# A change to a kernel

A Trainium2 kernel in raw Bass. Each change is traced through the code before it is run; then its result is given, and at the end why.

## The inputs

From the reference program:

~~~python
D_MODEL = 2048
BATCH = 1
SEQ = 1024
DEPTH = 1
DEC_BATCH = 1
DEC_SEQ = 64
PAST_LEN = 256
CHUNK = 64
E_POOL = 1024
N_POOL_GROUPS = 4
POOL_GROUP = E_POOL // N_POOL_GROUPS
POOL_WINDOWS = (2, 4, 8, 16)
POOL_BUF = max(POOL_WINDOWS) - 1
E_CONV = 1024
CONV_WIDTH = 3
CONV_BUF = CONV_WIDTH - 1
SPLIT_SIZES = (E_POOL, E_POOL, E_CONV, E_CONV, E_CONV, E_CONV, D_MODEL, D_MODEL)
IN_COLS = sum(SPLIT_SIZES)
SPLIT_IDX = tuple(int(i) for i in np.cumsum(SPLIT_SIZES)[:-1])
EPS = 1e-6
kernel_name = 'hybrid_pool_shortconv_gated_stream_step'
_drawn_inputs = setup_inputs
def setup_inputs(seed: int = 0) -> dict:
    key = jax.random.key(seed)
    ks = jax.random.split(key, 14)
    f32 = jnp.float32
    return {
        'x_prompt': jax.random.normal(ks[0], (BATCH, SEQ, D_MODEL), f32),
        'x_sample': jax.random.normal(ks[1], (DEC_BATCH, DEC_SEQ, D_MODEL), f32),
        'state_pool': jax.random.normal(ks[2], (DEPTH, DEC_BATCH, POOL_BUF, E_POOL), f32),
        'state_conv': jax.random.normal(ks[3], (DEPTH, DEC_BATCH, CONV_BUF, E_CONV), f32),
        'norm_g': 1.0 + 0.02 * jax.random.normal(ks[4], (DEPTH, D_MODEL), f32),
        'w_in': jax.random.normal(ks[5], (DEPTH, D_MODEL, IN_COLS), f32) * D_MODEL ** -0.5,
        'b_gate': 0.02 * jax.random.normal(ks[6], (DEPTH, 2 * D_MODEL), f32),
        'w_pool_mix': jax.random.normal(ks[7], (DEPTH, N_POOL_GROUPS, POOL_GROUP, POOL_GROUP), f32) * POOL_GROUP ** -0.5,
        'pool_scale': 1.0 + 0.02 * jax.random.normal(ks[8], (DEPTH, E_POOL), f32),
        'w_conv': jax.random.normal(ks[9], (DEPTH, CONV_WIDTH, E_CONV), f32) * CONV_WIDTH ** -0.5,
        'w_proj_pool': jax.random.normal(ks[10], (DEPTH, E_POOL, D_MODEL), f32) * E_POOL ** -0.5,
        'w_proj_conv': jax.random.normal(ks[11], (DEPTH, E_CONV, D_MODEL), f32) * E_CONV ** -0.5,
        'w_out': jax.random.normal(ks[12], (DEPTH, D_MODEL, D_MODEL), f32) * D_MODEL ** -0.5,
        'final_norm_g': 1.0 + 0.02 * jax.random.normal(ks[13], (D_MODEL,), f32),
    }
def setup_inputs(seed=0):
    import zlib
    import numpy as np
    out = dict(_drawn_inputs(seed))
    spreads = {}
    factors = {}
    for name, (base, spread) in spreads.items():
        noise = np.random.default_rng([zlib.crc32(name.encode()), seed]).standard_normal(out[name].shape)
        drawn = base * np.exp(spread * noise) if base else spread * noise
        out[name] = __import__('jax').numpy.asarray(drawn.astype(out[name].dtype))
    for name, factor in factors.items():
        out[name] = (out[name] * factor).astype(out[name].dtype)
    return out
~~~

## The kernel

This version passes the check below. Parts that the changes do not touch are left out, as marked.

~~~python
from contextlib import ExitStack
import concourse.bass as bass
from concourse import mybir
F32 = mybir.dt.float32
F32R = mybir.dt.float32r
ALU = mybir.AluOpType
ACT = mybir.ActivationFunctionType
P = 128
EPS = 1e-6
WINDOWS = (2, 4, 8, 16)
def bass_hybrid_stream_step(nc, x_prompt, x_sample, state_pool, state_conv, norm_g, w_in, b_gate,
                            w_pool_mix, pool_scale, w_conv, w_proj_pool, w_proj_conv, w_out,
                            final_norm_g, y_prompt, y_sample, new_pool_prompt, new_conv_prompt,
                            new_pool_sample, new_conv_sample):
    _, SEQ, D = x_prompt.shape
    DEC = x_sample.shape[1]
    E = w_proj_pool.shape[1]
    POOL_BUF = state_pool.shape[2]
    CONV_BUF = state_conv.shape[2]
    TAPS = w_conv.shape[1]
    GROUP = w_pool_mix.shape[2]
    HALO = POOL_BUF + CONV_BUF
    TOK = SEQ + DEC
    TH = TOK // 2
    HC = TH // 2
    A = 6 * P
    AH = A // 2
    B = TOK - A
    TT = -(-TOK // P)
    AT = A // P
    BT = -(-B // P)
    KD = D // P
    KE = E // P
    KQ = 4
    NG = E // GROUP
    R = 4
    assert KD == 4 * KQ and KE == 2 * KQ and NG == len(WINDOWS) and GROUP == 2 * P
    assert TH % 4 == 0 and TOK % P == DEC == BT * P - B
    NQ = 7
    TARGET = ((0, 0), (1, 1), (0, 1), (0, 1), (1, 1), (0, 0), (1, 0))
    XA, ZA, V, BG, CG, ZB, GA = (k * NG for k in range(7))
    GB = GA + 2 * NG
    ORDER, KIND = [], []
# ... lines 44 to 52 left out
    NOUT = D // (2 * P)
    H0, H1, YA, YB, M0, M1 = range(6)
    SIZES = (NIN, NIN, NOUT, NOUT, NOUT, NOUT)
    FIRST = [sum(SIZES[:ph]) for ph in range(7)]
    NP = FIRST[6]
    NS = NQ * NP
    CONV0 = 4 * NG
    GB0 = 8 * NG
    NB = D // P
    def phase(g):
        return max(ph for ph in range(6) if FIRST[ph] <= g)
    def is_partial(g):
        return phase(g) in (H1, M1)
# ... lines 66 to 76 left out
    def ring(g):
# ... lines 78 to 84 stand in the diff
    def is_kept(g):
        return g + 1 in (FIRST[H1], FIRST[M1])
    stored_after, n_stored = {}, [0, 0, 0]
    for g in range(FIRST[M1]):
        ph, j = phase(g), position(g)
# ... lines 90 to 94 left out
        stored_after[g] = n_stored[ring(g)]
    with ExitStack() as ctx:
        def sem(name):
            return ctx.enter_context(nc.semaphore(name))
        def tile(name, shape, dt=F32):
            return ctx.enter_context(nc.sbuf_tensor(name, [P, *shape], dt))
        OPS_B = NQ * KQ * 2 * TH * 4
        PB_B = 2 * TOK * 4
        XE_N = POOL_BUF + SEQ + POOL_BUF + DEC
        U_N = CONV_BUF + SEQ + CONV_BUF + DEC
        XE_B = -(-2 * XE_N * 4 // 32) * 32
        DS_B = 2 * 2 * HC * 4
        PB0 = OPS_B
        XE0 = PB0 + 3 * PB_B
        WS0 = XE0 + XE_B
        DS0 = WS0 + XE_B
# ... lines 111 to 115 left out
        def at(name, offset, shape, dt=F32):
            n = 4
            for k in shape:
                n *= k
            assert offset + n <= ARENA, name
            return nc.alloc_sbuf_tensor_at(name, [P, *shape], dt, offset=base + offset)
        ops = at("ops", 0, [NQ, KQ, 2, TH], F32R)
        ops_raw = [at(f"ops_raw{q}", q * KQ * 2 * TH * 4, [KQ, 2, TH]) for q in range(NQ)]
        pb = [at(f"pb{k}", PB0 + k * PB_B, [2, TOK]) for k in range(3)]
# ... lines 125 to 131 left out
        u = at("u", XE0, [2, U_N])
        zb_sig = at("zb_sig", XE0, [2, TOK])
        cv = at("cv", WS0, [2, U_N - CONV_BUF])
# ... lines 135 to 144 stand in the diff
        vec_rows = at("vec_rows", TT * D * 4 + KE * TOK * 4 + D * 4, [P])
        state_rows = at("state_rows", TT * D * 4 + KE * TOK * 4 + D * 4 + P * 4, [E])
        h0raw = at("h0raw", PB0, [KE, TOK])
# ... lines 148 to 168 left out
        ident = tile("ident", [P])
        NVEC = 2 * KD + KE + TAPS * KE
        vec = tile("vec", [NVEC])
        state = tile("state", [KE, HALO])
# ... lines 173 to 179 left out
        sums_a = tile("sums_a", [AT, NOUT])
        sums_b = tile("sums_b", [BT, NB])
        part = nc.dram_tensor("part", (NIN, P, 2 * TOK), F32, kind="Internal").ap()
# ... lines 183 to 192 stand in the diff
        flat = [b[:, :, :].rearrange("p b n -> p (b n)") for b in ps]
        def bank(s):
            g, q = divmod(s, NQ)
            chain, other, third = g % 2, 1 - g % 2, 2
# ... lines 197 to 211 left out
        def operand(ph):
            return (ops, ops_raw) if ph < M0 else (opm, opm_raw)
        V_B, V_S, V_W = 0, 2 * KD, 2 * KD + KE
# ... lines 215 to 221 left out
        def f32(a):
            return a.bitcast(F32)
        ident_made = sem("ident_made")
        const_set = sem("const_set")
        rows_landed = sem("rows_landed")
        setup_turned = sem("setup_turned")
        setup_copied = sem("setup_copied")
        g_landed = sem("g_landed")
        x_landed = [sem(f"x_landed{t}") for t in range(TT)]
# ... lines 231 to 233 left out
        x_scaled = sem("x_scaled")
# ... lines 235 to 240 stand in the diff
        s_made = sem("s_made")
        w_hi = sem("w_hi")
        w_lo = sem("w_lo")
        product_done = sem("product_done")
        act_drained = sem("act_drained")
        dve_drained = sem("dve_drained")
        ops_hi = sem("ops_hi")
        ops_lo = sem("ops_lo")
        ops_landed = [sem(f"ops_landed{k}") for k in range(NQ)]
        tb_landed = sem("tb_landed")
        tb_made = sem("tb_made")
        tb_stored = sem("tb_stored")
        pb_landed = [sem(f"pb_landed{k}") for k in range(3)]
        pb_stored = [sem(f"pb_stored{k}") for k in range(3)]
# ... lines 255 to 266 left out
        ya_made = sem("ya_made")
# ... lines 268 to 274 left out
        yb_made = sem("yb_made")
# ... lines 276 to 279 left out
        merged = sem("merged")
# ... lines 281 to 305 left out
        def weights_of(g, h):
            ph, j = phase(g), position(g)
# ... lines 308 to 315 stand in the diff
            return raw_pair(2 * g + h)[:, :, c * P:(c + 1) * P]
        def sb_of(g, q):
            return sb[:, (4 * g + q - 1) % 3, :].rearrange("p (kt c) -> p kt c", c=P)
        def prep_source(n):
            if n >= NS:
                cb, kq = divmod(n - NS, 4)
# ... lines 322 to 332 left out
        def x_rows(t):
            return x_prompt[0, t * P:(t + 1) * P, :] if t < SEQ // P else x_sample[0]
        def y_rows(t):
            return y_prompt[0, t * P:(t + 1) * P, :] if t < SEQ // P else y_sample[0]
# ... lines 337 to 358 stand in the diff
            stored_before[g] = seen[ring(g)]
            seen[ring(g)] = stored_after[g]
# ... lines 361 to 365 left out
        def where(kind, i):
            return FIRST[H1] + [j for j in range(NIN) if KIND[j] == kind][i]
        def wait_product_drained(eng, s):
            if s in act_count:
# ... lines 370 to 375 stand in the diff
                if m >= 2 * NP + 2 * NB:
# ... lines 377 to 392 left out
            def load_partial(g):
# ... lines 394 to 410 left out
                else:
# ... lines 412 to 415 left out
                    own = FIRST[M0] + j - 1
                    sp.wait_ge(pb_stored[ring(own)], stored_after[own])
# ... lines 418 to 449 stand in the diff
                    sp.wait_ge(pb_stored[2], stored_before_gates)
# ... lines 451 to 465 left out
            def load_mix(i):
# ... lines 467 to 470 left out
                sp.dma_start(mix_raw[:, :, :], w_pool_mix[0, i].rearrange("(kt p) d -> p kt d", p=P)) \
                    .then_inc(mix_landed, 16)
            def load_x_columns(j):
# ... lines 474 to 480 stand in the diff
                src = x_prompt[0, 0:A, j * 2 * P:(j + 1) * 2 * P].rearrange("(t p) c -> p t c", p=P)
                sp.dma_start(xcol[k][:, :, :], src).then_inc(xcol_landed[k], 16)
            def load_last_tokens(c):
                if c == 0:
                    for k in range(2):
                        sp.wait_ge(pb_stored[k], stored_before[FIRST[M0] + k])
# ... lines 487 to 493 stand in the diff
                sp.wait_ge(product_done, NS - NQ + 2)
                for t in range(BT):
                    sp.dma_start(res[0:rows(AT + t), t, :], x_rows(AT + t)).then_inc(res_landed, 16)
            def load_final(t):
                if t < 2:
                    for k in range(2):
                        sp.wait_ge(spilled[k], 16 * (NOUT // 2))
# ... lines 501 to 515 stand in the diff
            for s in range(NS):
                g, q = divmod(s, NQ)
# ... lines 518 to 526 left out
                if ph in (YA, YB) and q < 2:
                    load_gate((ph - YA) * NOUT + j, q)
                    if ph == YB:
# ... lines 530 to 541 stand in the diff
                    load_final_g()
# ... lines 543 to 557 left out
        def _(pool):
# ... lines 559 to 571 left out
            for t in range(TT):
                r = rows(t)
                pool.wait_ge(var_made, t + 1)
                nc.gpsimd.tensor_tensor(rstd[0:r, t:t + 1], var[0:r, t:t + 1], power[0:r, t:t + 1], ALU.pow) \
# ... lines 576 to 588 stand in the diff
                        wait_product_drained(pool, NQ * g + q)
            def store_pair(g):
                ph, j, k = phase(g), position(g), ring(g)
                if is_kept(g):
                    return
                if ph == H0:
                    whole_pair(g)
                    pool.dma_start(part[j], out_tile(g)[:, :, :].rearrange("p c t -> p (c t)")).then_inc(pb_stored[k], 16)
                if ph == H1 and KIND[j] == "gate":
# ... lines 598 to 624 stand in the diff
                    pool.dma_start(part_m[j], out_tile(g)[:, :, :].rearrange("p c t -> p (c t)")) \
                        .then_inc(pb_stored[k], 16)
                if ph == M1:
                    pool.wait_ge(summed, 2 * j + 2)
                    pool.dma_start(spill[:, j * 2 * P:(j + 1) * 2 * P].rearrange("(t p) c -> p t c", p=P),
                                   xcol[j % 2][:, :, :]).then_inc(spilled[j % 2], 16)
            def store_states():
                pool.wait_ge(states_copied, 1)
                r = 0
                for dst in (new_pool_prompt, new_pool_sample, new_conv_prompt, new_conv_sample):
                    n = dst.shape[2]
                    pool.dma_start(dst[0, 0], so[r:r + n, :]).then_inc(states_stored, 16)
                    r += n
# ... lines 638 to 654 stand in the diff
            for t in range(AT):
# ... lines 656 to 663 left out
        def _(pe):
            def product(s):
# ... lines 666 to 669 left out
                if j == 0:
# ... lines 671 to 677 stand in the diff
                    wait_product_drained(pe, s - 2 if g == FIRST[M0] else s - 5)
# ... lines 679 to 683 left out
                t, _ = operand(ph)
                for kt in range(KQ):
                    for w, half in ((hi, 0), (hi, 1), (lo, 0)):
                        for c in banks:
                            k = c - banks[0]
                            mm = nc.tensor.matmul(ps[b][:, c, 0:n], w[:, s % R, kt * P:(kt + 1) * P],
# ... lines 690 to 692 left out
                mm.then_inc(product_done, 1)
            def turn(t):
                r = rows(t)
# ... lines 696 to 705 stand in the diff
                    mm.then_inc(x_turned, 1)
# ... lines 707 to 733 left out
            def turn_last(cb):
# ... lines 735 to 738 left out
                for t in range(BT):
                    r = rows(AT + t)
                    mm = nc.tensor.transpose(flat[2 + cb % 2][0:r, t * P:(t + 1) * P],
# ... lines 742 to 754 stand in the diff
                ph, j = phase(g), g - FIRST[phase(g)]
                if ph == H1 and j < CONV0 and j % 4 == 3 and q >= 3:
# ... lines 757 to 785 left out
        def _(act):
# ... lines 787 to 797 left out
            def drain(s):
                g, q = divmod(s, NQ)
                if s not in act_count:
# ... lines 801 to 807 stand in the diff
                        act.wait_ge(ops_lo, NQ)
                act.wait_ge(product_done, s + 1)
                nc.scalar.copy(target(s), psum(s)).then_inc(act_drained, 1)
# ... lines 811 to 817 stand in the diff
                    act.wait_ge(h0_copied, TURNED_0)
                if o == 3:
                    act.wait_ge(h0_copied, TT)
# ... lines 821 to 832 left out
            def input_post(j, q):
# ... lines 834 to 845 left out
                if j < CONV0:
                    if r == 0 and q == 1:
# ... lines 848 to 854 stand in the diff
                    if r == 1 and q == 0:
                        act.wait_ge(dve_drained, dve_count[NQ * (FIRST[H1] + j - 1) + 6])
# ... lines 857 to 907 left out
            for t in range(0, TT, 2):
# ... lines 909 to 919 stand in the diff
                if t > 0:
                    act.wait_ge(row_squared, t)
# ... lines 922 to 933 stand in the diff
                if s > 0:
# ... lines 935 to 947 left out
                if ph == M1 and 2 <= j < 2 + KQ and q == 1:
                    c = j - 2
# ... lines 950 to 959 stand in the diff
                if kq == 0 and cb > 0:
                    act.wait_ge(product_done, n)
# ... lines 962 to 980 left out
        def _(dve):
# ... lines 982 to 1032 left out
                    nc.vector.tensor_tensor(target(s), target(s), psum(s), ALU.add).then_inc(dve_drained, 1)
# ... lines 1034 to 1045 stand in the diff
            def first_operand_lo(o):
                dve.wait_ge(ops_hi, o + 1)
                if o in (1, 2):
# ... lines 1049 to 1073 stand in the diff
                c, k = divmod(k, i + 2)
                if c == 0 and k == 0:
                    dve.wait_ge(halo_set, 2 * i + 2)
# ... lines 1077 to 1082 stand in the diff
                src = xe[:, c, :] if k == 0 else ws[:, (k - 1) % 2, :]
                if k > 0:
                    dve.wait_ge(window_step, steps[0])
                if k <= i:
                    nc.vector.tensor_tensor(ws[:, k % 2, 2 * n - 1:XE_N], src[:, 2 * n - 1:XE_N],
                                            src[:, n - 1:XE_N - n], ALU.add).then_inc(window_step, 1)
                    steps[0] += 1
                else:
                    head = src[:, POOL_BUF:2 * POOL_BUF]
                    nc.vector.tensor_tensor(head, head, ratio[:, i, :], ALU.mult).then_inc(window_step, 1)
                    steps[0] += 1
                    dve.wait_ge(window_step, steps[0])
                    dve.wait_ge(pool_tails, 2 * i + 2)
                    own = xe[:, c, POOL_BUF:XE_N]
                    nc.vector.scalar_tensor_tensor(own, src[:, POOL_BUF:XE_N], 1.0 / w, own, ALU.mult, ALU.subtract) \
                        .then_inc(diff_made, 1)
# ... lines 1099 to 1144 left out
            def conv_out(i, c):
# ... lines 1146 to 1151 left out
                each.then_inc(yb_made, 1)
# ... lines 1153 to 1160 stand in the diff
                            .then_inc(mix_w_lo, 1)
# ... lines 1162 to 1212 left out
            def scale_last(cb):
# ... lines 1214 to 1217 left out
                own = res[:, 0:BT - 1, cols]
                g = fin_g[:, cols].rearrange("p (a n) -> p a n", a=1).broadcast_to([P, BT - 1, P])
# ... lines 1220 to 1229 stand in the diff
                src = flat[(2 * t + 1) % 4].rearrange("p (k n) -> p k n", n=P)[:, :, 0:r]
                nc.vector.tensor_copy(h1raw[:, :, t * P:t * P + r], src).then_inc(h1_copied, 1)
# ... lines 1232 to 1238 left out
            for t in range(TT):
                r = rows(t)
                if t + 1 < TT:
                    variance(t + 1)
# ... lines 1243 to 1258 stand in the diff
                g, q = divmod(s, NQ)
                ph, j = phase(g), g - FIRST[phase(g)]
# ... lines 1261 to 1264 left out
                if g == 0 and q < 6:
                    first_operand_lo(q + 1)
                    if q in (0, 2):
# ... lines 1268 to 1275 stand in the diff
                    merge(g - 1, 1)
                if ph == M1 and j > 0 and q in (2, 3):
                    sum_columns(j - 1, q - 2)
                if ph == M1 and 2 <= j < 2 + KQ and q == 5:
                    c = j - 2
                    kts = slice(c * KQ, (c + 1) * KQ)
# ... lines 1282 to 1291 stand in the diff
                split_lo(n + R - 1)
                if cb == 0 and kq in (1, 2):
# ... lines 1294 to 1340 left out
    depth, _, pool_buf, e_pool = inputs['state_pool'].shape
# ... lines 1342 to 1345 left out
    for i, shape in enumerate(outs):
# ... lines 1347 to 1350 left out
~~~

## The check

Each version is built for the chip and then run in the instruction-level simulator with its race detector on. The run must end, and the outputs must be finite and agree with the reference within bounds. A version can fail by a data race, a semaphore race, a deadlock, NaN or inf, wrong values, a read of memory that it has not written, or a refusal by the build. The simulator fills memory that was never written with NaN and refuses most reads of bytes that still belong to an earlier tile.

## Change 1, to the kernel above

~~~diff
--- before.py
+++ after.py
@@ -78,7 +78,7 @@
         ph = phase(g)
         if ph in (H0, H1):
             return (g - (ph == H1)) % 3
-        return (g - FIRST[ph] + (ph == M1)) % 2
+        return (g - FIRST[ph] + (ph in (YA, YB, M1))) % 2
     def position(g):
         ph = phase(g)
         return (g - FIRST[ph] + (ph in (H0, M0))) % SIZES[ph]
@@ -135,10 +135,11 @@
         gate = [at(f"gate{c}", PB0 + 2 * PB_B + c * TOK * 4, [TOK]) for c in range(2)]
         ma = [at(f"ma{c}", DS0 + c * TOK * 4, [TOK]) for c in range(2)]
         so = at("so", DS0, [E])
-        tb_in = {ph: at(f"tb_in{ph}", XE0 if ph < M1 else WS0, [4, TH if ph < M0 else AH])
-                 for ph in (H1, YA, YB, M0, M1)}
-        tb_out = {ph: at(f"tb_out{ph}", WS0 if ph < M1 else DS0, [4, TH if ph < M0 else AH])
-                  for ph in (H1, YA, YB, M0, M1)}
+        tb_in = at("tb_in", XE0, [4, TH])
+        ts = {ph: at(f"ts{ph}", WS0, [4, TH if ph < M0 else AH]) for ph in (H1, YA, YB, M0, M1)}
+        waiting = {ph: [at(f"waiting{ph}_{k}", place, [KQ, TH if ph < M0 else AH]) for k, place in enumerate(places)]
+                   for ph, places in ((H1, (XE0, WS0)), (YA, (XE0, WS0)), (YB, (XE0, WS0)), (M0, (XE0,)),
+                                      (M1, (WS0, DS0)))}
         xn = at("xn", 0, [TT, D])
         h1raw = at("h1raw", TT * D * 4, [KE, TOK])
         gbc = at("gbc", TT * D * 4 + KE * TOK * 4, [D])
@@ -183,10 +184,8 @@
         part_m = nc.dram_tensor("part_m", (NOUT, P, 2 * A), F32, kind="Internal").ap()
         gates = nc.dram_tensor("gates", (4 * NG, P, 2, TOK), F32, kind="Internal").ap()
         part_a = nc.dram_tensor("part_a", (NOUT, P, 2, TOK), F32, kind="Internal").ap()
-        rawq = {ph: nc.dram_tensor(f"rawq{ph}", (P, 4, KQ, TH if ph < M0 else AH), F32, kind="Internal").ap()
-                for ph in (H1, YA, YB, M0, M1)}
-        sumq = {ph: nc.dram_tensor(f"sumq{ph}", (P, 4, KQ, TH if ph < M0 else AH), F32, kind="Internal").ap()
-                for ph in (H1, YA, YB, M0, M1)}
+        opq = {ph: nc.dram_tensor(f"opq{ph}", (P, 8, KQ, TH if ph < M0 else AH), F32, kind="Internal").ap()
+               for ph in (H1, YA, YB, M0, M1)}
         raw_b = nc.dram_tensor("raw_b", (P, KD, B), F32, kind="Internal").ap()
         spill = nc.dram_tensor("spill", (A, D), F32, kind="Internal").ap()
         ps = [ctx.enter_context(nc.psum_tensor(f"ps{b}", [P, 2, 512], F32)) for b in range(4)]
@@ -235,6 +234,7 @@
         x_turned = sem("x_turned")
         h0_copied = sem("h0_copied")
         h1_copied = sem("h1_copied")
+        h1_shared = sem("h1_shared")
         h1_stored = sem("h1_stored")
         t_made = sem("t_made")
         raw_landed = [sem(f"raw_landed{k}") for k in range(3)]
@@ -308,8 +308,7 @@
             w, k0, c = {H0: lambda: (w_in, 0, ORDER[j]), H1: lambda: (w_in, E, ORDER[j]),
                         YA: lambda: (w_proj_pool, 0, j), YB: lambda: (w_proj_conv, 0, j),
                         M0: lambda: (w_out, 0, j), M1: lambda: (w_out, E, j)}[ph]()
-            rows = slice(k0 + h * KQ * P, k0 + (h + 1) * KQ * P)
-            return w[0, rows, c * 2 * P:(c + 1) * 2 * P].rearrange("(kt p) c -> p kt c", p=P)
+            return w[0, k0:k0 + E, c * 2 * P:(c + 1) * 2 * P].rearrange("(kt h p) c -> h p kt c", h=2, p=P)[h]
         def raw_pair(m):
             return raw[:, m % 3, :].rearrange("p (kt c) -> p kt c", c=2 * P)
         def raw_block(g, c, h):
@@ -337,22 +336,27 @@
         def rows(t):
             return P if t < SEQ // P else DEC
         block = ctx.enter_context(nc.Block())
-        BUILD = [(NQ * (FIRST[H0] + 4 + k) + 3, H1, k) for k in range(KQ)]
-        BUILD += [(NQ * (FIRST[H1] + GB0 + 1) + 2 + 5 * k, (YA, YB)[k // KQ], k % KQ) for k in range(2 * KQ)]
-        BUILD += [(NQ * (FIRST[YB] + 5) + 4 * k, M0, k) for k in range(KQ)]
-        BUILD += [(NQ * (FIRST[M0] + 2 + k) + 3, M1, k) for k in range(KQ)]
-        BUILD_AT = {s: e for e, (s, _, _) in enumerate(BUILD)}
-        BUILD_LOAD_AT = {max(s - 3, BUILD[e - 1][0] + 1 if e > 0 else 0): e for e, (s, _, _) in enumerate(BUILD)}
-        BUILT = {ph: sum(p <= ph for _, p, _ in BUILD) for ph in range(6)}
-        SOURCE = ((0, 0), (1, 0), (1, 1), (0, 3), (1, 2), (0, 2), (1, 3))
-        HI_LAG, LO_LAG = 4, 5
-        B11, B12 = h0raw[:, 0:KQ, 0:TH], h0raw[:, 0:KQ, TH:TOK]
-        B21, B22 = h0raw[:, KQ:KE, 0:TH], h0raw[:, KQ:KE, TH:TOK]
+        SUMS = [(NQ * (FIRST[H0] + 4 + k) + 3, H1, k) for k in range(KQ)]
+        SUMS += [(NQ * (FIRST[H1] + 4 * (k + 1)), YA, k) for k in range(KQ)]
+        SUMS += [(NQ * (FIRST[H1] + CONV0 + 4 * (k + 1)) + 4, YB, k) for k in range(KQ)]
+        SUMS += [(NQ * (FIRST[YB] + k + 1) + 1, (M0, M1)[k // KQ], k % KQ) for k in range(NOUT)]
+        SUMS_AT = {s: e for e, (s, _, _) in enumerate(SUMS)}
+        SUMMED = {ph: sum(p <= ph for _, p, _ in SUMS) for ph in range(6)}
+        SOURCE = (0, 4, 5, 3, 6, 2, 7)
+        def rounded_at(ph, o):
+            return NQ * (FIRST[ph] - 1) + o + (1 if o < len(waiting[ph]) else 4)
+        ROUNDED = {rounded_at(ph, o): (ph, o) for ph in range(H1, 6) for o in range(NQ)}
+        SPLIT = {rounded_at(ph, o) + 1: (ph, o) for ph in range(H1, 6) for o in range(NQ)}
+        h0_half = h0raw[:, :, :].rearrange("p (kt h) n -> p h kt n", h=2)
+        h1_half = h1raw[:, :, :].rearrange("p (kt h) n -> p h kt n", h=2)
+        B11, B12 = h0_half[:, 0, :, 0:TH], h0_half[:, 0, :, TH:TOK]
+        B21, B22 = h0_half[:, 1, :, 0:TH], h0_half[:, 1, :, TH:TOK]
         T1, T2, T3, T4 = ops_raw[1][:, :, 1, :], ops_raw[2][:, :, 1, :], B12, t4[:, :, :]
         FIRST_SUMS = ((T1, B12, B11), (T2, B22, T1), (T4, B21, T2), (T3, B22, B12))
         FIRST_SOURCE = (B11, T1, T2, B22, T3, B21, T4)
         MADE = {1: 1, 2: 2, 6: 3, 4: 4}
         TURNED_0 = -(-TH // P)
+        SETUP, SHARED = 4, 4
         stored_before = {}
         seen = [0, 0, 0]
         for g in range(FIRST[M1]):
@@ -370,6 +374,12 @@
                 eng.wait_ge(act_drained, act_count[s])
             else:
                 eng.wait_ge(dve_drained, dve_count[s])
+        def wait_second_copied(eng, n):
+            if n <= SHARED:
+                eng.wait_ge(h1_copied, n)
+            else:
+                eng.wait_ge(h1_copied, SHARED)
+                eng.wait_ge(h1_shared, n - SHARED)
         @block.sync
         def _(sp):
             def load_weights(m):
@@ -418,32 +428,40 @@
                     sp.dma_start(pbm[ring(g)][:, :, :].rearrange("p c t -> p (c t)"), part_m[j]) \
                         .then_inc(pb_landed[ring(g)], 16)
             def load_operand(ph, o):
-                if o == 0:
-                    sp.wait_ge(tb_stored, 16 * BUILT[ph])
-                sp.wait_ge(product_done, NQ * (FIRST[ph] - 1) + o + 1)
-                kind, i = SOURCE[o]
-                sp.dma_start(operand(ph)[1][o][:, :, 1, :], (sumq if kind else rawq)[ph][:, i, :, :]) \
-                    .then_inc(ops_landed[o], 16)
-            def load_build(e):
-                _, ph, kt = BUILD[e]
+                if o < len(waiting[ph]):
+                    if o == 0:
+                        sp.wait_ge(tb_stored, 16 * SUMMED[ph])
+                    if ph == YA:
+                        for i in range(NG if o == 0 else 0):
+                            w = where("za", i)
+                            sp.wait_ge(pb_stored[ring(w)], stored_after[w])
+                        sp.wait_ge(yb_made, 2 * NG)
+                        sp.wait_ge(tb_stored, 16 * SUMMED[YB])
+                    if ph == YB:
+                        for i in range(NG if o == 0 else 0):
+                            w = where("zb", i)
+                            sp.wait_ge(pb_stored[ring(w)], stored_after[w])
+                        sp.wait_ge(ops_lo, NQ * YA + o + 1)
+                    if ph in (M0, M1):
+                        for i in range(KQ if o == 0 else 0):
+                            w = FIRST[YB] + (ph - M0) * KQ + i
+                            sp.wait_ge(pb_stored[ring(w)], stored_after[w])
+                        if ph == M0:
+                            sp.wait_ge(ops_lo, NQ * YB + 1)
+                        if o == 1:
+                            sp.wait_ge(merged, 2 * NOUT)
+                    dst = waiting[ph][o][:, :, :]
+                else:
+                    sp.wait_ge(product_done, NQ * (FIRST[ph] - 1) + o + 1)
+                    dst = operand(ph)[1][o][:, :, 1, :]
+                sp.dma_start(dst, opq[ph][:, SOURCE[o], :, :]).then_inc(ops_landed[o], 16)
+            def load_blocks(kt):
                 if kt == 0:
-                    if ph == H1:
-                        sp.wait_ge(h1_stored, 64)
-                        sp.wait_ge(ops_lo, NQ)
-                    for i in range(NG if ph in (YA, YB) else 0):
-                        w = where("za" if ph == YA else "zb", i)
-                        sp.wait_ge(pb_stored[ring(w)], stored_after[w])
-                    if ph == YA:
-                        sp.wait_ge(yb_made, 2 * NG)
-                    if ph in (M0, M1):
-                        for k in range(NOUT // 2):
-                            w = FIRST[YB] + (ph - M0) * NOUT // 2 + k
-                            sp.wait_ge(pb_stored[ring(w)], stored_after[w])
-                    if ph == M1:
-                        sp.wait_ge(tb_stored, 16 * BUILT[M0])
-                if e > 0:
-                    sp.wait_ge(tb_made, 4 * e)
-                sp.dma_start(tb_in[ph][:, :, :], rawq[ph][:, :, kt, :]).then_inc(tb_landed, 16)
+                    sp.wait_ge(h1_stored, 64)
+                    sp.wait_ge(ops_lo, NQ)
+                else:
+                    sp.wait_ge(tb_made, 4 * kt)
+                sp.dma_start(tb_in[:, :, :], opq[H1][:, 0:4, kt, :]).then_inc(tb_landed, 16)
             def load_gate(k, c):
                 i = 2 * k + c
                 if i < 2:
@@ -474,7 +492,7 @@
                 k = j % 2
                 if j < 2:
                     sp.wait_ge(gated, 4 * NOUT)
-                    sp.wait_ge(tb_stored, 16 * BUILT[M1])
+                    sp.wait_ge(ops_lo, NQ * M1 + 2)
                 else:
                     sp.wait_ge(spilled[k], 16 * (j // 2))
                     sp.wait_ge(squared, AT * (j - 1))
@@ -487,7 +505,7 @@
                 sp.dma_start(opb_raw[c][:, :, 1, :], raw_b[:, c * KQ:(c + 1) * KQ, :]) \
                     .then_inc(opb_landed[c], 16)
             def load_final_g():
-                sp.wait_ge(tb_made, 4 * BUILT[M1])
+                sp.wait_ge(ops_lo, NQ * M1 + 2)
                 sp.dma_start(fin_g[:, :], final_norm_g.rearrange("(a d) -> a d", a=1).broadcast_to([P, D])) \
                     .then_inc(fin_g_landed, 16)
             def load_last_rows():
@@ -501,15 +519,15 @@
                 else:
                     sp.wait_ge(fin_stored[t % 2], 16 * (t // 2))
                 sp.dma_start(fin[t % 2][:, :], spill[t * P:(t + 1) * P, :]).then_inc(fin_landed[t % 2], 16)
-            for r, src in ((V_B, b_gate[0].rearrange("(r c) -> r c", c=P)),
-                           (V_S, pool_scale[0].rearrange("(r c) -> r c", c=P)),
-                           (V_W, w_conv[0].rearrange("w (r c) -> (w r) c", c=P))):
-                sp.dma_start(vec_rows[r:r + src.shape[0], :], src).then_inc(rows_landed, 16)
-            sp.dma_start(state_rows[0:POOL_BUF, :], state_pool[0, 0]).then_inc(rows_landed, 16)
-            sp.dma_start(state_rows[POOL_BUF:HALO, :], state_conv[0, 0]).then_inc(rows_landed, 16)
-            for t in range(TT):
-                if t % 2 == 1:
-                    sp.dma_start(xn[0:rows(t), t, :], x_rows(t)).then_inc(x_landed[t], 16)
+            for t in range(1, TT, 2):
+                sp.dma_start(xn[0:rows(t), t, :], x_rows(t)).then_inc(x_landed[t], 16)
+                if t == 1:
+                    for r, src in ((V_B, b_gate[0].rearrange("(r c) -> r c", c=P)),
+                                   (V_S, pool_scale[0].rearrange("(r c) -> r c", c=P)),
+                                   (V_W, w_conv[0].rearrange("w (r c) -> (w r) c", c=P))):
+                        sp.dma_start(vec_rows[r:r + src.shape[0], :], src).then_inc(rows_landed, 16)
+                    sp.dma_start(state_rows[0:POOL_BUF, :], state_pool[0, 0]).then_inc(rows_landed, 16)
+                    sp.dma_start(state_rows[POOL_BUF:HALO, :], state_conv[0, 0]).then_inc(rows_landed, 16)
                 if t == 5:
                     for m in range(3):
                         load_weights(m)
@@ -530,12 +548,15 @@
                         load_first_branch(j, q)
                 if q == 4:
                     load_weights(2 * g + 4)
-                if ph < M1 and g + 1 == FIRST[ph + 1] and q > 0:
+                if ph < M1 and g + 2 == FIRST[ph + 1] and q == 5:
+                    for o in range(len(waiting[ph + 1])):
+                        load_operand(ph + 1, o)
+                if ph < M1 and g + 1 == FIRST[ph + 1] and q > len(waiting[ph + 1]):
                     load_operand(ph + 1, q - 1)
                 if H0 < ph and j == 0 and q == 0:
                     load_operand(ph, NQ - 1)
-                if s in BUILD_LOAD_AT:
-                    load_build(BUILD_LOAD_AT[s])
+                if ph == H0 and 4 <= g < 4 + KQ and q == 0:
+                    load_blocks(g - 4)
                 if ph == M1 and q == 2 and j < KQ:
                     load_last_tokens(j)
                 if ph == M1 and q == 2 and j == KQ:
@@ -576,13 +597,18 @@
                     .then_inc(rstd_made, 1)
             for i in (0, 2, 1, 3):
                 kq, th = divmod(i, 2)
-                pool.wait_ge(h1_copied, TT if th == 1 else TURNED_0)
-                pool.dma_start(rawq[H1][:, i, :, :], h1raw[:, kq * KQ:(kq + 1) * KQ, th * TH:(th + 1) * TH]) \
-                    .then_inc(h1_stored, 16)
-            def store_build(e):
-                _, ph, kt = BUILD[e]
+                wait_second_copied(pool, TT if th == 1 else TURNED_0)
+                pool.dma_start(opq[H1][:, i, :, :], h1_half[:, kq, :, th * TH:(th + 1) * TH]).then_inc(h1_stored, 16)
+            def store_sums(e):
+                _, ph, kt = SUMS[e]
                 pool.wait_ge(tb_made, 4 * e + 4)
-                pool.dma_start(sumq[ph][:, :, kt, :], tb_out[ph][:, :, :]).then_inc(tb_stored, 16)
+                pool.dma_start(opq[ph][:, 4:8, kt, :], ts[ph][:, :, :]).then_inc(tb_stored, 16)
+            def store_blocks(g, ph, kt):
+                n = TH if ph < M0 else AH
+                own = pb[ring(g)]
+                pool.dma_start(opq[ph][:, 0, kt, :], own[:, 0, 0:n]).then_inc(pb_stored[ring(g)], 16)
+                pool.dma_start(opq[ph][:, 2:4, kt, :], own[:, 1, 0:2 * n].rearrange("p (b n) -> p b n", n=n)) \
+                    .then_inc(pb_stored[ring(g)], 16)
             def whole_pair(g):
                 for q in range(NQ):
                     if q >= 3:
@@ -598,27 +624,20 @@
                     i = ORDER[j] - GA
                     pool.wait_ge(gate_made, 2 * [x for x in range(NIN) if KIND[x] == "gate"].index(j) + 2)
                     pool.dma_start(gates[i], pb[k][:, :, :]).then_inc(pb_stored[k], 16)
-                if ph == H1 and KIND[j] in ("za", "zb"):
-                    if KIND[j] == "za":
-                        i = ORDER[j] - ZA
-                        pool.wait_ge(ya_made, 4 * i + 4)
-                    else:
-                        i = ORDER[j] - ZB
-                        pool.wait_ge(yb_made, 2 * i + 2)
-                    kq, kt = divmod(2 * i, KQ)
-                    for th in range(2):
-                        pool.dma_start(rawq[YA if KIND[j] == "za" else YB][:, 2 * kq + th, kt:kt + 2, :],
-                                       pb[k][:, :, th * TH:(th + 1) * TH]).then_inc(pb_stored[k], 16)
+                if ph == H1 and KIND[j] == "za":
+                    i = ORDER[j] - ZA
+                    pool.wait_ge(ya_made, 4 * i + 4)
+                    store_blocks(g, YA, i)
+                if ph == H1 and KIND[j] == "zb":
+                    i = ORDER[j] - ZB
+                    pool.wait_ge(yb_made, 2 * i + 2)
+                    store_blocks(g, YB, i)
                 if ph == YA:
                     pool.wait_ge(gated, 2 * j + 2)
                     pool.dma_start(part_a[j], pb[k][:, :, :]).then_inc(pb_stored[k], 16)
                 if ph == YB:
                     pool.wait_ge(merged, 2 * j + 2)
-                    kh, kt = divmod(2 * j, KE)
-                    kq, kt = divmod(kt, KQ)
-                    for th in range(2):
-                        pool.dma_start(rawq[M0 + kh][:, 2 * kq + th, kt:kt + 2, :],
-                                       pb[k][:, :, th * AH:(th + 1) * AH]).then_inc(pb_stored[k], 16)
+                    store_blocks(g, (M0, M1)[j // KQ], j % KQ)
                     pool.dma_start(raw_b[:, 2 * j:2 * j + 2, :], pb[k][:, :, A:TOK]).then_inc(pb_stored[k], 16)
                 if ph == M0:
                     whole_pair(g)
@@ -638,17 +657,17 @@
             for s in range(NS):
                 g, q = divmod(s, NQ)
                 ph, j = phase(g), g - FIRST[phase(g)]
-                if q == 0:
-                    if ph == H1 and CONV0 < j <= GB0 and (j - CONV0) % 4 == 0:
-                        store_pair(g - 1)
-                    if g > 0 and not (phase(g - 1) == H1 and KIND[g - 1 - FIRST[H1]] in ("za", "zb")):
-                        store_pair(g - 1)
-                    if ph == H1 and j < CONV0 and j % 4 == 3:
+                if q == 0 and g > 0:
+                    if ph == H1 and 0 < j <= CONV0 and j % 4 == 0:
+                        store_pair(g - 2)
+                    if not (phase(g - 1) == H1 and KIND[g - 1 - FIRST[H1]] in ("za", "zb")):
                         store_pair(g - 1)
                     if ph == YA and j == 1:
                         store_states()
-                if s in BUILD_AT:
-                    store_build(BUILD_AT[s])
+                if q == 4 and ph == H1 and CONV0 < j <= GB0 and (j - CONV0) % 4 == 0:
+                    store_pair(g - 1)
+                if s - 2 in SUMS_AT:
+                    store_sums(SUMS_AT[s - 2])
             store_pair(NP - 1)
             pool.wait_ge(norm_step, 2)
             nc.gpsimd.tensor_tensor(rstd[:, 0:AT], var[:, 0:AT], power[:, 0:AT], ALU.pow).then_inc(norm_step, 1)
@@ -671,7 +690,7 @@
                     pe.wait_ge(ops_lo, NQ * ph + q + 1)
                 if s == 0:
                     pe.wait_ge(h0_copied, TT)
-                    pe.wait_ge(h1_copied, TT)
+                    wait_second_copied(pe, TT)
                 elif q == 0 and g > 0:
                     wait_product_drained(pe, s - 2)
                 elif q == 1 and g > 0:
@@ -696,10 +715,12 @@
                 pe.wait_ge(x_scaled, t + 1)
                 for a in range(2):
                     b = (2 * t + a) % 4
-                    if t == 0:
+                    if t == SETUP:
                         pe.wait_ge(setup_copied, 2)
-                    if t >= 2:
-                        pe.wait_ge((h0_copied, h1_copied)[a], t - 1)
+                    if t >= 2 and a == 0:
+                        pe.wait_ge(h0_copied, t - 1)
+                    if t >= 2 and a == 1:
+                        wait_second_copied(pe, t - 1)
                     for k in range(KE):
                         mm = nc.tensor.transpose(flat[b][:, k * P:k * P + r],
                                                  xn[0:r, t, (a * KE + k) * P:(a * KE + k + 1) * P], ident[0:r, 0:r])
@@ -742,13 +763,16 @@
                                              ob[:, cb % 2, t * P:t * P + r], ident[:, :])
                 mm.then_inc(b_turned, 1)
             pe.wait_ge(ident_made, 2)
-            pe.wait_ge(rows_landed, 80)
-            nc.tensor.transpose(flat[0][:, 0:NVEC], vec_rows[0:NVEC, :], ident[0:NVEC, 0:NVEC]).then_inc(setup_turned, 1)
-            for k in range(KE):
-                mm = nc.tensor.transpose(flat[0][:, 512 + 32 * k:512 + 32 * k + HALO],
-                                         state_rows[0:HALO, k * P:(k + 1) * P], ident[0:HALO, 0:HALO])
-            mm.then_inc(setup_turned, 1)
             for t in range(TT):
+                if t == SETUP:
+                    pe.wait_ge(rows_landed, 80)
+                    pe.wait_ge(h0_copied, SETUP - 1)
+                    nc.tensor.transpose(flat[0][:, 0:NVEC], vec_rows[0:NVEC, :], ident[0:NVEC, 0:NVEC]) \
+                        .then_inc(setup_turned, 1)
+                    for k in range(KE):
+                        mm = nc.tensor.transpose(flat[0][:, 512 + 32 * k:512 + 32 * k + HALO],
+                                                 state_rows[0:HALO, k * P:(k + 1) * P], ident[0:HALO, 0:HALO])
+                    mm.then_inc(setup_turned, 1)
                 turn(t)
             for s in range(NS):
                 g, q = divmod(s, NQ)
@@ -801,7 +825,7 @@
                     return
                 if q == 0:
                     if g == FIRST[M0]:
-                        act.wait_ge(tb_made, 4 * BUILT[M0])
+                        act.wait_ge(ops_lo, NQ * M0 + 1)
                     elif stored_before[g] > 0:
                         act.wait_ge(pb_stored[ring(g)], stored_before[g])
                     if 0 < g < 3:
@@ -811,7 +835,9 @@
             def operand_hi(ph, o):
                 t, t_raw = operand(ph)
                 act.wait_ge(ops_landed[o], 16 * ph)
-                nc.scalar.copy(t[:, o, :, 0, :], t_raw[o][:, :, 1, :]).then_inc(ops_hi, 1)
+                act.wait_ge(product_done, NQ * (FIRST[ph] - 1) + o + 1)
+                src = waiting[ph][o][:, :, :] if o < len(waiting[ph]) else t_raw[o][:, :, 1, :]
+                nc.scalar.copy(t[:, o, :, 0, :], src).then_inc(ops_hi, 1)
             def first_operand_hi(o):
                 if o == 0:
                     act.wait_ge(x_turned, 2 * TURNED_0)
@@ -848,7 +874,7 @@
                         if i > 0:
                             act.wait_ge(ds_lo, 4 * i)
                         else:
-                            act.wait_ge(tb_made, 4 * BUILT[H1])
+                            act.wait_ge(ops_lo, NQ * H1 + 1)
                         nc.scalar.copy(xe[:, :, 0:POOL_BUF], zero[:, :, :]).then_inc(halo_set, 1)
                         nc.scalar.copy(xe[:, :, POOL_BUF + SEQ:2 * POOL_BUF + SEQ],
                                        state[:, 2 * i:2 * i + 2, 0:POOL_BUF]).then_inc(halo_set, 1)
@@ -909,11 +935,15 @@
                 act.dma_start(xn[0:rows(t), t, :], x_rows(t)).then_inc(x_landed[t], 16)
                 if t == 0:
                     act.dma_start(gbc[:, :], norm_g.broadcast_to([P, D])).then_inc(g_landed, 16)
-            def copy_first(t):
+            def copy_turned(t):
                 r = rows(t)
                 act.wait_ge(x_turned, 2 * t + 1)
                 src = flat[2 * t % 4].rearrange("p (k n) -> p k n", n=P)[:, :, 0:r]
                 nc.scalar.copy(h0raw[:, :, t * P:t * P + r], src).then_inc(h0_copied, 1)
+                if t >= SHARED:
+                    act.wait_ge(x_turned, 2 * t + 2)
+                    src = flat[(2 * t + 1) % 4].rearrange("p (k n) -> p k n", n=P)[:, :, 0:r]
+                    nc.scalar.copy(h1raw[:, :, t * P:t * P + r], src).then_inc(h1_shared, 1)
             for t in range(TT):
                 r = rows(t)
                 act.wait_ge(x_landed[t], 16)
@@ -922,12 +952,12 @@
                 nc.scalar.activation(junk[0:r, :], xn[0:r, t, :], ACT.Square, accum_out=ssq[0:r, t:t + 1]) \
                     .then_inc(row_squared, 1)
                 if t > 1:
-                    copy_first(t - 2)
-            copy_first(TT - 2)
+                    copy_turned(t - 2)
+            copy_turned(TT - 2)
             first_operand_hi(0)
             for n in range(R - 1):
                 split_hi(n)
-            copy_first(TT - 1)
+            copy_turned(TT - 1)
             for s in range(NS):
                 g, q = divmod(s, NQ)
                 ph, j = phase(g), g - FIRST[phase(g)]
@@ -950,10 +980,8 @@
                     act.wait_ge(opb_landed[c], 16)
                     nc.scalar.copy(opb[:, c * KQ:(c + 1) * KQ, 0, :], opb_raw[c][:, :, 1, :]) \
                         .then_inc(opb_hi, 1)
-                if ph < M1 and g + 1 == FIRST[ph + 1] and q >= HI_LAG:
-                    operand_hi(ph + 1, q - HI_LAG)
-                if H0 < ph and j == 0 and q < HI_LAG:
-                    operand_hi(ph, q + NQ - HI_LAG)
+                if s in ROUNDED:
+                    operand_hi(*ROUNDED[s])
             for n in range(NS, NW):
                 cb, kq = divmod(n - NS, 4)
                 split_hi(n + R - 1)
@@ -1034,12 +1062,13 @@
             def operand_lo(ph, o):
                 t, t_raw = operand(ph)
                 dve.wait_ge(ops_hi, NQ * ph + o + 1)
-                nc.vector.tensor_tensor(t[:, o, :, 1, :], t_raw[o][:, :, 1, :], f32(t[:, o, :, 0, :]), ALU.subtract) \
-                    .then_inc(ops_lo, 1)
+                src = waiting[ph][o][:, :, :] if o < len(waiting[ph]) else t_raw[o][:, :, 1, :]
+                nc.vector.tensor_tensor(t[:, o, :, 1, :], src, f32(t[:, o, :, 0, :]), ALU.subtract).then_inc(ops_lo, 1)
             def first_operand_sum(k):
                 dst, one, other = FIRST_SUMS[k]
                 if k == 0:
                     dve.wait_ge(h0_copied, TT)
+                    dve.wait_ge(x_turned, 2 * TT)
                 if k in (1, 2):
                     dve.wait_ge(t_made, k)
                 nc.vector.tensor_tensor(dst, one, other, ALU.subtract).then_inc(t_made, 1)
@@ -1049,25 +1078,37 @@
                     dve.wait_ge(t_made, o + 1)
                 nc.vector.tensor_tensor(ops[:, o, :, 1, :], FIRST_SOURCE[o], f32(ops[:, o, :, 0, :]), ALU.subtract) \
                     .then_inc(ops_lo, 1)
-            def build(e):
-                _, ph, _ = BUILD[e]
-                src, dst = tb_in[ph], tb_out[ph]
-                dve.wait_ge(tb_landed, 16 * e + 16)
-                if e > 0:
-                    dve.wait_ge(tb_stored, 16 * e)
-                else:
-                    dve.wait_ge(ops_lo, NQ)
-                if ph == M1:
-                    dve.wait_ge(merged, 2 * NOUT)
-                for k, (d, a, b) in enumerate(((dst[:, 0, :], src[:, 1, :], src[:, 0, :]),
-                                               (dst[:, 2, :], src[:, 3, :], src[:, 1, :]),
-                                               (dst[:, 1, :], src[:, 3, :], dst[:, 0, :]),
-                                               (dst[:, 3, :], src[:, 2, :], dst[:, 1, :]))):
+            def block_sums(e, steps):
+                _, ph, kt = SUMS[e]
+                n, dst = TH if ph < M0 else AH, ts[ph]
+                if ph == H1:
+                    src = [tb_in[:, i, :] for i in range(4)]
+                else:
+                    own = pb[ring(where("za" if ph == YA else "zb", kt) if ph < M0 else FIRST[YB] + (ph - M0) * KQ + kt)]
+                    src = [own[:, i // 2, i % 2 * n:(i % 2 + 1) * n] for i in range(4)]
+                if 0 in steps:
+                    if e > 0:
+                        dve.wait_ge(tb_stored, 16 * e)
+                    if ph == H1:
+                        dve.wait_ge(tb_landed, 16 * kt + 16)
+                    if ph == YA:
+                        dve.wait_ge(ya_made, 4 * kt + 4)
+                    if ph == YB:
+                        dve.wait_ge(yb_made, 2 * kt + 2)
+                    if ph in (M0, M1):
+                        dve.wait_ge(merged, 2 * ((ph - M0) * KQ + kt) + 2)
+                        dve.wait_ge(ops_lo, NQ * YB + 2)
+                for k, (d, one, other) in enumerate(((dst[:, 0, :], src[1], src[0]),
+                                                     (dst[:, 2, :], src[3], src[1]),
+                                                     (dst[:, 1, :], src[3], dst[:, 0, :]),
+                                                     (dst[:, 3, :], src[2], dst[:, 1, :]))):
+                    if k not in steps:
+                        continue
                     if k == 2:
                         dve.wait_ge(tb_made, 4 * e + 1)
                     if k == 3:
                         dve.wait_ge(tb_made, 4 * e + 3)
-                    nc.vector.tensor_tensor(d, a, b, ALU.subtract).then_inc(tb_made, 1)
+                    nc.vector.tensor_tensor(d, one, other, ALU.subtract).then_inc(tb_made, 1)
             steps = [0]
             def window(i, k):
                 w = WINDOWS[i]
@@ -1077,6 +1118,9 @@
                     dve.wait_ge(dve_drained, dve_count[NQ * (FIRST[H1] + 4 * i) + 6])
                     if i > 0:
                         dve.wait_ge(za_gated, 2 * i)
+                        dve.wait_ge(tb_stored, 16 * (SUMMED[H1] + i))
+                    else:
+                        dve.wait_ge(ops_lo, NQ * H1 + 2)
                 if c == 1 and k == 0:
                     dve.wait_ge(diff_made, 2 * i + 1)
                 n = 1 << k
@@ -1153,8 +1197,8 @@
             def input_post(j, q):
                 i, r = divmod(j, 4)
                 if j < CONV0:
-                    if r in (1, 2) and (r - 1) * NQ + q < 2 * (i + 2):
-                        window(i, (r - 1) * NQ + q)
+                    if r in (1, 2) and 0 <= (r - 1) * NQ + q - 2 < 2 * (i + 2):
+                        window(i, (r - 1) * NQ + q - 2)
                     if r == 2 and q == 1:
                         dve.wait_ge(mix_w_hi, i + 1)
                         nc.vector.tensor_tensor(mix_lo[:, :, :], mix_raw[:, :, :], f32(mix_hi[:, :, :]), ALU.subtract) \
@@ -1220,10 +1264,6 @@
                 nc.vector.tensor_tensor(own, own, g, ALU.mult).then_inc(b_scaled, 1)
                 own = res[0:DEC, BT - 1, cols]
                 nc.vector.tensor_tensor(own, own, fin_g[0:DEC, cols], ALU.mult).then_inc(b_scaled, 1)
-            dve.wait_ge(setup_turned, 2)
-            nc.vector.tensor_copy(vec[:, :], flat[0][:, 0:NVEC]).then_inc(setup_copied, 1)
-            nc.vector.tensor_copy(state[:, :, :], flat[0][:, 512:512 + 32 * KE].rearrange(
-                "p (j n) -> p j n", n=32)[:, :, 0:HALO]).then_inc(setup_copied, 1)
             def copy_second(t):
                 r = rows(t)
                 dve.wait_ge(x_turned, 2 * t + 2)
@@ -1243,16 +1283,19 @@
                 dve.wait_ge(rstd_made, t + 1)
                 nc.vector.scalar_tensor_tensor(xn[0:r, t, :], xn[0:r, t, :], rstd[0:r, t:t + 1], gbc[0:r, :],
                                                ALU.mult, ALU.mult).then_inc(x_scaled, 1)
-                if t > 1:
+                if 1 < t < SHARED + 2:
                     copy_second(t - 2)
-            copy_second(TT - 2)
+                if t == SETUP:
+                    dve.wait_ge(setup_turned, 2)
+                    nc.vector.tensor_copy(vec[:, :], flat[0][:, 0:NVEC]).then_inc(setup_copied, 1)
+                    nc.vector.tensor_copy(state[:, :, :], flat[0][:, 512:512 + 32 * KE].rearrange(
+                        "p (j n) -> p j n", n=32)[:, :, 0:HALO]).then_inc(setup_copied, 1)
             weight_sum(1)
             first_operand_lo(0)
             for n in range(R - 1):
                 split_lo(n)
                 if n + 2 < R:
                     weight_sum(n + 2)
-            copy_second(TT - 1)
             first_operand_sum(0)
             first_operand_sum(1)
             for s in range(NS):
@@ -1268,8 +1311,10 @@
                         first_operand_sum(q // 2 + 2)
                 if ph == H1:
                     input_post(j, q)
-                if s in BUILD_AT:
-                    build(BUILD_AT[s])
+                if s in SUMS_AT:
+                    block_sums(SUMS_AT[s], (0, 1))
+                if s - 1 in SUMS_AT:
+                    block_sums(SUMS_AT[s - 1], (2, 3))
                 if ph in (YA, YB) and q == 6:
                     merge(g, 0)
                 if q == 0 and g > 0 and phase(g - 1) in (YA, YB):
@@ -1282,10 +1327,8 @@
                     dve.wait_ge(opb_hi, c + 1)
                     nc.vector.tensor_tensor(opb[:, kts, 1, :], opb_raw[c][:, :, 1, :], f32(opb[:, kts, 0, :]),
                                             ALU.subtract).then_inc(opb_lo, 1)
-                if ph < M1 and g + 1 == FIRST[ph + 1] and q >= LO_LAG:
-                    operand_lo(ph + 1, q - LO_LAG)
-                if H0 < ph and j == 0 and q < LO_LAG:
-                    operand_lo(ph, q + NQ - LO_LAG)
+                if s in SPLIT:
+                    operand_lo(*SPLIT[s])
             drain(NS - 1)
             for n in range(NS, NW):
                 cb, kq = divmod(n - NS, 4)
~~~

### Trace

1. The hunks, in order:
   - `ring`: YA, YB and M1 now use (g - FIRST + 1) % 2.
   - Arena: `tb_in` [4, TH] at XE0; `ts` at WS0 for all five phases; `waiting` at XE0/WS0/DS0.
   - DRAM: `rawq` and `sumq` become `opq` with 8 blocks.
   - New semaphore `h1_shared`.
   - `weights_of`: rows split as (kt h p).
   - `BUILD` becomes `SUMS`; new `SOURCE`, `ROUNDED`, `SPLIT`, and interleaved `h0_half` and `h1_half`.
   - SP: `load_operand`, `load_blocks`, changed waits for x columns and fin_g, reordered setup loads.
   - Pool: `store_sums`, `store_blocks`, later za and zb stores.
   - PE: setup transposes moved to t == 4.
   - ACT: `operand_hi` reads `waiting`, copies of h1 for t >= 4, halo wait.
   - DVE: `operand_lo`, `block_sums` in two halves, window shifted by two slots with new waits, setup copies moved.

2. Constants. TOK = 1088, TH = 544, AH = 384, NIN = 40, CONV0 = 16, GB0 = 32, NOUT = 8, FIRST = 0, 40, 80, 88, 96, 104, 112, TT = 9. `SUMS` by pair and slot: H1 at g = 4..7, q = 3; YA at g = 44, 48, 52, 56, q = 0; YB at g = 60, 64, 68, 72, q = 4; M0/M1 at g = 89..96, q = 1. So e = 0..3 is H1, 4..7 YA, 8..11 YB, 12..19 M. The order of e is the order in time.

3. Layout. Does the (kt h p) weight split match the operands? Channel k = 256 kt + 128 h + p. Pair i has c = h and kt = i, so `own[:, 0, 0:n]` is B11 and `own[:, 1, 0:2 * n]` is B21 and B22, stored at `opq` indices 0 and 2:4. `SOURCE = (0, 4, 5, 3, 6, 2, 7)` reads B11, T1, T2, B22, T3, B21, T4, the same roles as the old tuple. Index 1 is written only for H1, where `load_blocks` reads 0:4. `raw_b` keeps its natural order. The counts for `pb_stored` stay two transfers for za and zb and three for YB.

4. h0 interleaving. `h0raw` lies over the three pb buffers and XE0, so row 1 of pb[0] now holds an h = 1 block. Whether the drains of g = 0 reach it depends on `out_tile` and `target`, which are left out. The printed guard `if 0 < g < 3:` covers g = 1 and 2 only. Undecided here.

5. Slots of rounding. For H1 the base is 7*39 = 273: o = 0, 1 give 274, 275 and o = 2..6 give 279..283, all distinct. For M0 with one waiting operand, o = 0 gives +1 and o = 1 gives +5. `ops_landed[o]` gets one transfer a phase, so 16*ph is exact. The loads cover o = 2..5 at q = 3..6 and o = 6 at the next q = 0.

6. H1 waiting operands. They go over `tb_in` and `ts`: `sp.wait_ge(tb_stored, 16 * SUMMED[ph])` is 64, and each store waited for `tb_made`, so both buffers are free. Later the halo write waits for `ops_lo` 8 and the first window for 9. Closed.

7. Turned rows. PE turn(t) for t >= 2 waits for h1 copy t - 1 through `wait_second_copied`: copies 1..4 on DVE, 5..9 on ACT under `h1_shared`. At t == 4, `h0_copied` 3 frees flat[0], last used at t = 2; turn(4) then waits for `setup_copied` 2, which DVE gives in its own iteration t = 4 after x_scaled 5. No cycle.

8. `ts` in the pool part of H1. ts[YA] for kt = 0 is written at g = 44, q = 0 and 1; the Pool queue sends it at s - 2, that is g = 44, q = 2. The next writer of those bytes is `ws` of window i = 1 at g = 45. The line `dve.wait_ge(tb_stored, 16 * (SUMMED[H1] + i))` demands 80, e = 0..4 landed. For i = 3 it demands 112, e = 0..6. So each window is ordered after the store before it. The store of e = 7 (g = 56) has no window after it.

9. Who else owns WS0? `cv = at("cv", WS0, [2, U_N - CONV_BUF])`, 2*1090*4 = 8720 bytes; `ts` is 4*544*4 = 8704 bytes at the same offset. They share nearly all their bytes. Formerly the YA and YB builds started only at g = 40 + 33 = 73, after all four conv groups. Now e = 7..10 fall before or between conv groups.

10. Does anything order the cv of a conv group after the store of the previous sums? Take e = 8. At g = 60, q = 4, `block_sums` waits `tb_stored` 128 and `yb_made` 2, so conv group 0 has finished with its cv. DVE writes ts[YB] at q = 4 and 5. Pool then waits `tb_made` 36 and issues `pool.dma_start(opq[ph][:, 4:8, kt, :], ts[ph][:, :, :]).then_inc(tb_stored, 16)` in slot q = 6. Conv group 1 spans j = 20..23 and must fill cv before `conv_out` raises `yb_made` to 4. The next DVE wait on `tb_stored` is at e = 9, g = 64, for 144, and that sum first needs `yb_made` 4. Hence cv of group 1 is written between ts of e = 8 and the first wait that knows its store is over.

11. Could another wait cover it? The waiters on `tb_stored` in the new code are `load_operand` on SP (YA's at g = 78, far later), `block_sums`, and `window`. The DVE conv body is left out but is unchanged; the old program had raised `tb_stored` only to 64 before its conv groups, so an old wait for 144 there would never have been met. `pb_stored` counts other transfers, and the Trainium skill's DMA page says one transfer's completion does not order another even on the same queue. It names the completion semaphore as the ordering an author has. Pool's program order only gives the issue. Nothing orders the cv write with the DMA read of ts.

12. The same at the other places. e = 7: ts[YA] kt = 3 is stored from g = 56, q = 2, and conv group 0 writes cv before `yb_made` 2, while the first DVE wait for 128 is at g = 60. So that pair of accesses is unordered as well, and is the earliest. e = 9 and 10 repeat it for groups 2 and 3.

13. Other reuse. za in pb is read by the sums at g = 44; that ring is written again at g = 45, and product 315 needs weights split by DVE after its slot 309, with VectorE a strict FIFO by the Trainium skill. Closed. M0: sums wait `ops_lo` NQ*YB + 2 for WS0; load of M1 o = 1 at DS0 waits `merged` 16. Closed.

14. Weighing. Layout, counts and operand order hold. The fault met first is the missing order between the DMA that reads ts at WS0 and the conv writes of cv in the same bytes; it stands on every schedule for a detector, even where timing keeps the values right. Forecast: a data race in SBUF at the conv groups of H1.

Verdict before the run: it fails with a data race (chance of passing: 10 in 100).

### Result

The version failed with a data race.

~~~text
RaceCondition: Single-core race (core 0)
WRITE(pb2_59) without proper synchronization with prior op READ(pb2_59) which is DVE instruction #723, but this WRITE is only synchronized with DVE instructions through #722. The current op is SDMA packets on HWDGE queue of SP (qSPDynamicHW) engines 0,1,2,3,4,5,6,7,8,9,10,11,12,13,14,15 (#117 on engine 0).
Prior Instruction I-27588 : DVE TensorTensor wait:S[ya_made]>=4 out=[dt.float32@ts2_77_set:[[2176, 128], [1, 544]]] in=[dt.float32@pb2_59_set+544:[[2176, 128], [1, 544]], dt.float32@pb2_59_set:[[2176, 128], [1, 544]]] op=AluOpType.subtract  update:S[tb_made]++1
Current Instruction I-353 :  SP DMACopy wait:S[pb_stored1]>=32 out=[dt.float32@pb2_59_set:[[2176, 128], [1, 2176]]] in=[dt.float32@part_set+1392640:[[2176, 128], [1, 2176]]] queue=qSPDynamicHW mode=Copy oob_is_err=True cce_op=AluOpType.bypass single_packet=False ant_dge_precooked=True  update:S[pb_landed2]+=16
~~~

## Trying a fix

The write is SP's load of `part[5]` (1392640 = 5 * 128 * 2176), pair 45, into `pb[2]`; the read is the first `block_sums` subtraction of e = 4, from pair 42 in that buffer. Step 13 followed the product, not this load. Likely the load also waits for pair 42's store. That store waits only for `ya_made` 4, as the sum does, so its landing says nothing of the sum. The new `block_sums` reads set this off; the zb stores likewise wait only for `yb_made`. Let each za and zb store follow its four sums; `pb_stored` then covers every later writer. Waiting in Pool needs no hidden line. Step 10's `cv` fault remains: DVE must see the store of e = 7 + i land before conv group i fills `cv`.

~~~diff
--- before.py
+++ after.py
@@ -628,8 +628,10 @@
                     i = ORDER[j] - ZA
                     pool.wait_ge(ya_made, 4 * i + 4)
+                    pool.wait_ge(tb_made, 4 * (SUMMED[H1] + i + 1))
                     store_blocks(g, YA, i)
                 if ph == H1 and KIND[j] == "zb":
                     i = ORDER[j] - ZB
                     pool.wait_ge(yb_made, 2 * i + 2)
+                    pool.wait_ge(tb_made, 4 * (SUMMED[YA] + i + 1))
                     store_blocks(g, YB, i)
                 if ph == YA:
@@ -1310,4 +1312,6 @@
                     if q in (0, 2):
                         first_operand_sum(q // 2 + 2)
+                if ph == H1 and CONV0 < j < GB0 and j % 4 == 1 and q == 0:
+                    dve.wait_ge(tb_stored, 16 * (SUMMED[YA] + j // 4 - NG))
                 if ph == H1:
                     input_post(j, q)
~~~

For pair 42 Pool now waits for `tb_made` 20, given by DVE at g = 44, q = 1; zb 0 waits for 36, given at g = 60, q = 5. Both precede the matching `store_sums`, and the sums that give these counts need no store that Pool issues behind the new waits, so Pool meets no cycle. DVE's wait at g = 57 asks for 128, whose store Pool issues after slot g = 56, q = 1; at g = 61 it asks for 144. The remaining risk is a hidden early `cv` write, or another reuse in left-out lines. Chance of passing: 66 in 100.

The patched version passed the check.

The run confirms both mends together on the simulator, not on a chip. The Pool waits cure the reported race with real order: they hold the za and zb stores until their sums are done. The load's wait for pair 42's store stands in left-out lines; the wait that the message prints, `pb_stored1` at 32, is for another ring, so the passing run is what supports it. The zb wait was not run alone, and left-out lines may already order the refill after the zb sums. "Step 10's `cv` fault remains" is not shown by a run: it and the DVE wait rest on left-out conv lines, untested alone. The YB pairs' stores still wait only for `merged`, so they do not vouch for their sums. The patched run reported no race there; what orders the next writers rests in part on left-out lines.

## Why change 1 failed

A store's completion semaphore vouches for its own read of the buffer and for what Pool waited for before issuing it, not for another engine's read of the same bytes that Pool did not wait for. Before the change `build` read `tb_in`, filled from `rawq`, so DVE had no such read. A chip is exposed too: the Trainium skill's DMA page says that waits happen on the issuing sequencer and the engines just consume their queues.

The trace in hindsight. The forecast named the right kind of failure by a wrong cause. Step 13 held the right place, and its "Closed" for za is false: the argument about product 315 covers the drain only, and SP's load is not held by it. Step 11 is false in "does not order another even on the same queue": within one ring a later packet's write comes after an earlier packet's read, so a later store's full completion can vouch for an earlier read on the engines that both use. Step 14 is false in "The fault met first": the reported one comes at the first pool group. Steps 10 to 12 rest on conv lines left out. The patched version orders that pair with a DVE wait; whether it races without the wait was not run.

To carry over. When a change makes a compute engine read a rotating buffer directly, find every next writer of that buffer, the DMA that refills it as well as the drain, and check that some chain of waits and program order puts each of them after the new read.
